# A change to a kernel

A Trainium2 kernel in Tile for eight cores. Each change is traced through the code before it is run; then its result is given, and at the end why.

## The inputs

From the reference program:

~~~python
D_MODEL = 1024
BATCH = 1
SEQ = 1024
DEPTH = 1
GRID_W = 64
MEM_LEN = 256
ML_HEADS = 4
ML_WIDTH = D_MODEL // 2
ML_DIM = ML_WIDTH // ML_HEADS
ML_CHUNK = 128
NA_HEADS = 8
NA_WIDTH = D_MODEL - ML_WIDTH
NA_DIM = NA_WIDTH // NA_HEADS
NA_ROWS = 8
NA_COLS = 16
XA_HEADS = 4
XA_DIM = D_MODEL // XA_HEADS
D_FF = 128 * ((8 * D_MODEL // 3 + 127) // 128)
IN_COLS = 4 * ML_WIDTH + 4 * ML_HEADS + 3 * NA_WIDTH
DN_ALPHA = (2.0 * DEPTH) ** 0.25
DN_BETA = (8.0 * DEPTH) ** -0.25
LN_EPS = 1e-5
kernel_name = "hybrid_mlstm_natten_encoder"
_drawn_inputs = setup_float32
def setup_float32(seed: int = 0) -> dict:
    key = jax.random.key(0)
    ks = jax.random.split(key, 28)
    L = DEPTH
    nrm = lambda k, shape: jax.random.normal(k, shape, jnp.float32)
    fb = jnp.linspace(3.0, 6.0, ML_HEADS, dtype=jnp.float32)
    f_fwd = 4 * ML_WIDTH + ML_HEADS
    f_bwd = 4 * ML_WIDTH + 3 * ML_HEADS
    b_in = 0.02 * nrm(ks[5], (L, IN_COLS))
    b_in = b_in.at[:, f_fwd:f_fwd + ML_HEADS].add(fb).at[:, f_bwd:f_bwd + ML_HEADS].add(fb)
    return {
        'x': nrm(ks[0], (BATCH, SEQ, D_MODEL)),
        'mem': nrm(ks[1], (BATCH, MEM_LEN, D_MODEL)),
        'ln_in_w': 1.0 + 0.02 * nrm(ks[2], (D_MODEL,)),
        'ln_in_b': 0.02 * nrm(ks[3], (D_MODEL,)),
        'w_in': nrm(ks[4], (L, D_MODEL, IN_COLS)) * D_MODEL ** -0.5,
        'b_in': b_in,
        'ml_norm_w': 1.0 + 0.02 * nrm(ks[6], (L, ML_WIDTH)),
        'na_rpb': 0.02 * nrm(ks[7], (L, NA_HEADS, 2 * NA_ROWS - 1, 2 * NA_COLS - 1)),
        'w_mix_out': nrm(ks[8], (L, D_MODEL, D_MODEL)) * (D_MODEL ** -0.5 * DN_BETA),
        'b_mix_out': 0.02 * nrm(ks[9], (L, D_MODEL)),
        'ln1_w': 1.0 + 0.02 * nrm(ks[10], (L, D_MODEL)),
        'ln1_b': 0.02 * nrm(ks[11], (L, D_MODEL)),
        'w_xq': nrm(ks[12], (L, D_MODEL, D_MODEL)) * D_MODEL ** -0.5,
        'w_xkv': nrm(ks[13], (L, D_MODEL, 2 * D_MODEL)) * D_MODEL ** -0.5,
        'w_xo': nrm(ks[14], (L, D_MODEL, D_MODEL)) * (D_MODEL ** -0.5 * DN_BETA),
        'b_xo': 0.02 * nrm(ks[15], (L, D_MODEL)),
        'ln2_w': 1.0 + 0.02 * nrm(ks[16], (L, D_MODEL)),
        'ln2_b': 0.02 * nrm(ks[17], (L, D_MODEL)),
        'w_up': nrm(ks[18], (L, D_MODEL, 2 * D_FF)) * D_MODEL ** -0.5,
        'b_up': 0.02 * nrm(ks[19], (L, 2 * D_FF)),
        'w_dw': nrm(ks[20], (L, 3, 2 * D_FF)) * 3.0 ** -0.5,
        'b_dw': 0.02 * nrm(ks[21], (L, 2 * D_FF)),
        'w_down': nrm(ks[22], (L, D_FF, D_MODEL)) * (D_FF ** -0.5 * DN_BETA),
        'b_down': 0.02 * nrm(ks[23], (L, D_MODEL)),
        'ln3_w': 1.0 + 0.02 * nrm(ks[24], (L, D_MODEL)),
        'ln3_b': 0.02 * nrm(ks[25], (L, D_MODEL)),
    }
def setup_float32(seed=0):
    import zlib
    import numpy as np
    out = dict(_drawn_inputs(seed))
    spreads = {}
    factors = {'ml_norm_w': 21.518,
     'na_rpb': 171.859,
     'b_mix_out': 11.62,
     'ln1_w': 2.793,
     'ln1_b': 2.737,
     'b_xo': 3.286,
     'ln2_w': 2.724,
     'ln2_b': 2.698,
     'b_up': 6.462,
     'b_dw': 6.243,
     'b_down': 13.011,
     'ln3_w': 23.203,
     'ln3_b': 22.851}
    for name, (base, spread) in spreads.items():
        noise = np.random.default_rng([zlib.crc32(name.encode()), seed]).standard_normal(out[name].shape)
        drawn = base * np.exp(spread * noise) if base else spread * noise
        out[name] = jnp.asarray(drawn.astype(out[name].dtype))
    for name, factor in factors.items():
        out[name] = (out[name] * factor).astype(out[name].dtype)
    return out
def setup_inputs():
    return {k: jnp.asarray(v).astype(jnp.bfloat16) for k, v in setup_float32(0).items()}
~~~

## The kernel

This version passes the check below. Parts that the changes do not touch are left out, as marked.

~~~python
from contextlib import ExitStack
import numpy as np
import ml_dtypes
from concourse import mybir, bass
from concourse.libnrt import PhysicalAddress, get_dma_mask_from_physical, logical_to_physical_core_id
A = mybir.AluOpType
AF = mybir.ActivationFunctionType
AX = mybir.AxisListType
BF = mybir.dt.bfloat16
F32 = mybir.dt.float32
GROUPS = [list(range(8))]
ALPHA = 2.0 ** 0.25
EPS = 1e-5
def input_shard_spec():
    ab = ("core_a", "core_b")
    al = ("core_a", "core_b", "hbm")
    return {
        "x": (None, al, None),
        "mem": (None, "hbm", None),
        "ml_norm_w": (None, ab),
        "na_rpb": (None, al, None, None),
        "w_xq": (None, None, ab),
        "w_xo": (None, ab, None),
    }
def kernel(tc, ins, outs):
# ... lines 26 to 29 left out
    hi = np.float32(ALPHA).astype(bf16)
    lo = (np.float64(ALPHA) - hi.astype(np.float64)).astype(bf16)
# ... lines 32 to 44 left out
    fl = np.zeros((128, 128))
# ... lines 46 to 58 left out
    NOSYNC = mybir.DependencyInfo(mybir.DependencyClass.NoSync, mybir.DependencyReason.DATA)
    SYNC = mybir.DependencyInfo(mybir.DependencyClass.Sync, mybir.DependencyReason.DATA)
    with (
# ... lines 62 to 65 left out
        tc.tile_pool(name="dr", bufs=1, space=bass.MemoryType.DRAM) as dr,
    ):
        ET = mybir.EngineType
        es.enter_context(tc.manual_schedule(engines={ET.PE, ET.Pool}))
        mix_stack = es.enter_context(ExitStack())
        mix = mix_stack.enter_context(tc.sbuf_pool(name="mix", bufs=1))
        T = lambda shape, dt, name: mix.tile(shape, dt, name=name)
        S = lambda shape, dt, name: sb.tile(shape, dt, name=name)
        def bank(name):
            return pp.tile([128, 512], F32, name=name, tag="bank")
        def bankb(name):
            return pp.tile([128, 8, 128], BF, name=name, tag="bank")
        def coll(pieces, stream=None, **kw):
            args = {} if stream is None else {"stream": stream}
            with tc.collective(
                replica_groups=GROUPS, shared_outs=[o for o, _ in pieces], sems=len(pieces), **args
            ) as cc:
                incs = []
                for (o, i), r in zip(pieces, cc.sems):
                    incs.append(cc.remote_dma_broadcast_einops(o, i, remote_sem=r, **kw))
                for (o, i), r, inc in zip(pieces, cc.sems, incs):
                    cc.wait_inc(r, inc, acquire=[o])
            return cc
        def chip(arm):
            rank = arm.logical % 8
            base = arm.logical - rank
            return rank, [logical_to_physical_core_id(base + r, arm.node_id_4, trn_type="TRN2") for r in range(8)]
        def to_partner(cc, dst, src):
            for arm in tc.SwitchCoreId([ET.Pool]):
                rank, phys = chip(arm)
                to = PhysicalAddress.from_phys(phys[rank ^ 1], node_id=arm.node_id_4)
                mask = get_dma_mask_from_physical(phys[rank], phys[rank ^ 1])
                cc.remote_dma(dst, src, remote_sem=cc.sems[0], pid=to.pnc, routing_id=to.rid, dma_engine_mask=mask)
                cc.wait_inc(
                    cc.sems[0], bin(get_dma_mask_from_physical(phys[rank ^ 1], phys[rank])).count("1"), acquire=[dst]
                )
# ... lines 102 to 112 left out
        rpd = dr.tile([15, 128], BF, name="rpd")
# ... lines 114 to 117 left out
        win = sb.tile([128, 8, 708], BF, name="win", tag="Aall")
# ... lines 119 to 123 left out
        HCOL = {0: 0, 1: 128, 2: 512, 3: 256}
        NCOL = {0: 384, 1: 448, 2: 640}
        def load_win(n):
            return nc.sync.dma_start(
                out=win[:, :, HCOL[n] : HCOL[n] + 128], in_=wi[:, :, ds(head * 128 + 512 * n, 128)]
            )
# ... lines 130 to 155 left out
        def rstd_of(var_ap, out_ap_, n):
            tmp = rot.tile([128, n], F32, name="rstd_tmp")
            nc.vector.tensor_scalar_add(tmp[:], var_ap, EPS)
            nc.gpsimd.tensor_tensor(out=out_ap_, in0=tmp[:], in1=nhalf[:, 0:n], op=A.pow)
        def ln_stats(quarters):
            st = rot.tile([128, 4, 6], F32, name="ln_st")
            mv = rot.tile([128, 2], F32, name="ln_mv")
            rs = rot.tile([128, 1], F32, name="ln_rs")
            nm = rot.tile([128, 1], F32, name="ln_nm")
            for c, part in enumerate(quarters):
                nc.vector.bn_stats(out=st[:, c, :], in_=part)
            nc.vector.bn_aggr(out=mv[:], in_=st[:, 0 : len(quarters), :])
            rstd_of(mv[:, 1:2], rs[:], 1)
            nc.vector.scalar_tensor_tensor(out=nm[:], in0=mv[:, 0:1], scalar=-1.0, in1=rs[:], op0=A.mult, op1=A.mult)
            return mv, rs, nm
        def layernorm_T(quarters, wcol, bcol, name, mid=None, warm=(0, 0), done=None):
            mv, rs, nm = ln_stats(quarters)
            xn = sb.tile([128, 1024], BF, name="xn_" + name, tag="xn")
# ... lines 174 to 186 left out
            h = sb.tile([128, 8, 128], BF, name="hT_" + name, tag="hTl", bufs=2)
# ... lines 188 to 204 left out
        def keep_warm(n):
            p = bank("warm")
            for _ in range(n):
                nc.tensor.matmul(p[:], lhsT=warm_src[:, 0:128], rhs=warm_src[:], start=True, stop=True)
        THREE = ((0, 512), (512, 768), (768, 1024))
        TWO = ((0, 512), (512, 1024))
        def resid_banks(hT_, bias_row, name, spans=THREE):
            ps = []
            for lo, hi in spans:
                p = bank(f"po_{name}{lo}")
                nc.tensor.matmul(p[:, 0 : hi - lo], lhsT=orow[:], rhs=bias_row[:, lo:hi], start=True, stop=False)
                for kk in range(lo // 128, hi // 128):
                    c0 = 128 * kk - lo
                    for w in (aih, ail):
                        nc.tensor.matmul(p[:, c0 : c0 + 128], lhsT=hT_[:, kk, :], rhs=w, start=False, stop=False)
                ps.append(p[:, 0 : hi - lo])
            return ps
        def resid_quarters(ps):
            return [ps[0][:, 0:256], ps[0][:, 256:512], ps[1], ps[2]]
        def accumulate(ps, terms, stop, spans=THREE):
            for p, (lo, hi) in zip(ps, spans):
                for n, (lhsT, rhs) in enumerate(terms):
                    nc.tensor.matmul(p, lhsT=lhsT, rhs=rhs[:, lo:hi], start=False, stop=(stop and n == len(terms) - 1))
        warm = S([1, 4], F32, "warm")
# ... lines 229 to 231 left out
        def load_vti(xi):
            pvin = bankb("pvin")
            nc.tensor.transpose(pvin[:, 0, 0:16], vin[:, :], idb[0:16, 0:16])
            cp = nc.vector.tensor_copy(out=vti[:], in_=pvin[:, 0, 0:16])
            tc.add_manual_dep(cp.ins, xi.ins.name, NOSYNC, reason="behind the statistics")
# ... lines 237 to 240 left out
        hT = [sb.tile([128, 8, 2, 128], BF, name=f"hTg{a}", tag=f"big{a}") for a in range(4)]
        c0 = coll([(hT[a][:], h0T[:, 2 * a : 2 * a + 2, :]) for a in range(4)], repeat="R p k t -> S p R k t")
        H = lambda r, k: hT[k // 2][:, r, k % 2, :]
        flag = S([128, 1], F32, "flag")
        fl_i = nc.gpsimd.memset(flag[:], 0.0)
        tc.add_manual_dep(fl_i.ins, c0.last_trigger.ins.name, NOSYNC, reason="behind the allgather")
# ... lines 247 to 249 left out
        def later(dma, inst=None):
            tc.add_manual_dep(dma.ins, (inst or fl_i).ins.name, SYNC, reason="behind the allgather")
        later(nc.sync.dma_start(out=btr[0:64], in_=toe))
        later(nc.sync.dma_start(out=btr[64:128], in_=toe))
        later(nc.sync.dma_start(out=cf[:], in_=c_f32[:, :, :]))
        later(nc.sync.dma_start(out=cna[:], in_=c_na[:, :]))
        later(load_win(1))
        later(nc.sync.dma_start(out=selt[:], in_=c_sel[ds(pid, 1), :, :].rearrange("a p n -> (a p) n")))
# ... lines 258 to 262 left out
        later(nc.sync.dma_start(out=vec[32:33, :], in_=ins["ml_norm_w"][:, :]))
        mem = T([128, 1024], BF, "mem")
        later(nc.sync.dma_start(out=mem[:], in_=ins["mem"][0]))
# ... lines 266 to 270 left out
        later(nc.sync.dma_start(out=wxk[:], in_=kv[:, :, ds(head * 256, 256)]))
        later(nc.sync.dma_start(out=wxq[:], in_=ins["w_xq"][0].rearrange("(k p) n -> p k n", p=128)))
        later(nc.sync.dma_start(out=wxv[:], in_=kv[:, :, ds(head * 256 + 1024, 256)]))
        later(nc.sync.dma_start(out=wxo[:], in_=ins["w_xo"][0].rearrange("(k p) n -> p k n", p=128)))
        vecf = S([10, 352], BF, "vecf")
        two = lambda nm: ins[nm][0].rearrange("(s c) -> s c", s=2)[:, ds(pid * 352, 352)]
        later(nc.sync.dma_start(out=vecf[0:2, :], in_=two("b_up")))
        later(nc.sync.dma_start(out=vecf[2:4, :], in_=two("b_dw")))
# ... lines 279 to 281 left out
        rows = {}
# ... lines 283 to 287 left out
        def behind_ln(op):
            tc.add_manual_dep(op.ins, ln_in_end[0].ins.name, NOSYNC, reason="behind the first layer norm")
# ... lines 290 to 332 left out
        oth = ds(4 - half * 4, 4)
        def proj_part(p, c0_, rsel, ks):
            for k in ks:
                nc.tensor.matmul(
                    p[:], lhsT=win[:, k, c0_ : c0_ + 128], rhs=hT[k // 2][:, rsel, k % 2, :], start=(k == 0), stop=(k == 7)
                )
        def proj(c0_, rsel, name):
            p = bank("pj_" + name)
            proj_part(p, c0_, rsel, range(8))
            return p
        p_n = [bank("pj_n0"), bank("pj_n1")]
        def v_part(a):
            for p, base, c0_ in ((pvr, half * 4, 512), (pwr, 4 - half * 4, 640)):
                for i in range(4):
                    for k in (2 * a, 2 * a + 1):
                        nc.tensor.matmul(
                            p(i), lhsT=hT[a][:, ds(base + i, 1), k % 2, :].rearrange("p a t -> p (a t)"),
                            rhs=win[:, k, c0_:708], start=False, stop=(k == 7), skip_group_check=True,
                        )
# ... lines 352 to 383 left out
        def na_max(pr):
            nm = rot.tile([128, 1], F32, name="na_nm")
            nc.vector.tensor_reduce(out=nm[:], in_=npS[pr][:], axis=AX.X, op=A.max, negate=True)
            P = nP[pr] = rot.tile([128, 512], BF, name="na_P")
            sm = rot.tile([128, 1], F32, name="na_sm")
            nc.scalar.activation(P[:], npS.pop(pr)[:], AF.Exp, bias=nm[:], accum_out=sm[:])
            nrc[pr] = sm
        def na_norm(pr):
            rc = rot.tile([128, 1], F32, name="na_rc")
            nc.vector.reciprocal(rc[:], nrc.pop(pr)[:])
            Pn = nPn[pr] = rot.tile([128, 512], BF, name="na_Pn")
            nc.vector.tensor_scalar(out=Pn[:], in0=nP.pop(pr)[:], scalar1=rc[:], scalar2=None, op0=A.mult)
        def na_t(pr):
            pT = bankb("pT")
            Pn = nPn.pop(pr)
            for m in range(4):
                nc.tensor.transpose(pT[:, m, :], Pn[:, 128 * m : 128 * m + 128], idb)
            PT = nPT[pr] = rot.tile([128, 4, 128], BF, name="na_PT")
            nc.scalar.copy(PT[:], pT[:, 0:4, :])
        pOs = {}
        def na_o(pr):
# ... lines 405 to 408 left out
            PT = nPT.pop(pr)
# ... lines 410 to 422 left out
        wf, wb = [], []
        def ml_own(i):
# ... lines 425 to 427 left out
            df = rot.tile([128, 512], BF, name="d_f")
            if i < 3:
                nc.scalar.activation(df[:, c0 + 128 : 512], mb[:, 0, c0 + 128 : 512], AF.Exp, bias=gs[:, i : i + 1], scale=-1.0)
            if i > 0:
                nc.scalar.activation(df[:, 0:c0], mb[:, 1, 0:c0], AF.Exp, bias=gs[:, 4 + i : 5 + i], scale=-1.0)
            tf = T([128, 512], BF, f"w_f{i}")
            tb_ = T([128, 2, 128], BF, f"w_b{i}")
            if i < 3:
                nc.vector.tensor_tensor(out=tf[:, c0 + 128 : 512], in0=pS[:, c0 + 128 : 512], in1=df[:, c0 + 128 : 512], op=A.mult)
            if i > 0:
                nc.vector.tensor_tensor(out=tf[:, 0:c0], in0=pS[:, 0:c0], in1=df[:, 0:c0], op=A.mult)
            nc.vector.tensor_tensor(
                out=tb_[:], in0=pS[:, c0 : c0 + 128].unsqueeze(1).broadcast_to([128, 2, 128]), in1=dd[:, :, i, :], op=A.mult
            )
            wf.append(tf)
            wb.append(tb_)
        for a in range(4):
            if a == 3:
                v_part(a)
            for c in range(2):
                proj_part(p_n[c], 384, slice(4 * c, 4 * c + 4), (2 * a, 2 * a + 1))
            if a < 3:
                v_part(a)
# ... lines 451 to 462 left out
        sp = T([128, 2, 8], F32, "g_sp")
        nc.scalar.activation(sp[:], fx, AF.Softplus, scale=-1.0)
        nc.scalar.activation(warm[:, 3:4], sp[0:1, 0, 0:1], AF.Exp)
        nc.vector.tensor_tensor_scan(
            out=pre[:, 0, 1:9], data0=sp[:, 0, :], data1=z8[:], initial=0.0, op0=A.add, op1=A.add
        )
        nc.vector.tensor_tensor_scan(
            out=pre[:, 1, 0:8][:, ::-1], data0=sp[:, 1, ::-1], data1=z8[:], initial=0.0, op0=A.add, op1=A.add
        )
        for c in range(2):
            cs_ = slice(512 * c, 512 * c + 512)
            nc.scalar.activation(nkT[:, cs_], p_n[c][64:128, :], AF.Identity, bias=bcol[64:128, 3:4])
            nc.vector.tensor_scalar(
                out=nqT[:, cs_], in0=p_n[c][0:64, :], scalar1=bcol[0:64, 3:4], scalar2=0.125, op0=A.add, op1=A.mult
            )
        p_k = bank("pj_k")
        proj_part(p_k, 128, own, range(4))
        pA = bank("pA")
        for d_, tri in ((0, trif), (1, trib)):
            nc.tensor.matmul(pA[:, 8 * d_ : 8 * d_ + 8], lhsT=tri, rhs=sp[:, d_, :], start=True, stop=False)
# ... lines 483 to 486 left out
        nc.vector.tensor_tensor(
            out=g[:].rearrange("p (d b) -> p d b", d=2), in0=pA[:, 0:16].rearrange("p (d b) -> p d b", d=2), in1=igt, op=A.add
        )
        gs = T([128, 16], F32, "gs")
# ... lines 491 to 501 left out
        for d_ in range(2):
            nc.gpsimd.tensor_tensor(
                out=md[:, d_], in0=gs[:, 4 * d_ : 4 * d_ + 4].unsqueeze(2).broadcast_to([128, 4, 128]),
                in1=msk[:, d_, :].unsqueeze(1).broadcast_to([128, 4, 128]), op=A.subtract,
# ... lines 506 to 508 left out
        for j in range(2):
            nc.scalar.copy(vaug[:, 2 * j : 2 * j + 2, 0:128], pvv[j][:, :, 0:128])
        nc.scalar.activation(mkT[:], p_k[:], AF.Identity, bias=bcol[:, 1:2])
        na_s(0)
        pX = bank("pX")
        for n in range(2):
            nc.tensor.transpose(pX[:, 128 * n : 128 * n + 128], xm[:, n : n + 1].broadcast_to([128, 128]), idf)
        pg = [bank("pgb0"), bank("pgb1")]
        for d_ in range(2):
            for i in range(4):
# ... lines 519 to 526 left out
        for d_ in range(2):
            nc.vector.tensor_scalar(
                out=ini[:, d_ : d_ + 1], in0=xb[:, 0:1], scalar1=selt[:, 1 - d_ : 2 - d_], scalar2=0.0, op0=A.mult, op1=A.max
            )
        ninx = T([128, 1], F32, "ninx")
        nc.vector.tensor_scalar(out=ninx[:], in0=xb[:, 1:2], scalar1=0.0, scalar2=-1.0, op0=A.max, op1=A.mult)
        inx = T([128, 1], F32, "inx")
        nc.vector.tensor_tensor(out=inx[:], in0=ini[:, 0:1], in1=ini[:, 1:2], op=A.max)
        ex = T([128, 4], F32, "ex")
        nc.scalar.activation(ex[:], gs[:, 12:16], AF.Exp, bias=ninx[:])
        vx = T([128, 4, 130], BF, "vx")
        nc.gpsimd.tensor_tensor(out=vx[:], in0=vaug[:], in1=ex[:].unsqueeze(2).broadcast_to([128, 4, 130]), op=A.mult)
        na_max(0)
        na_s(1)
        p_q = proj(0, own, "q")
        nc.scalar.activation(mqT[:], p_q[:], AF.Identity, bias=bq[:], scale=dh)
        pko = bankb("pko")
        for b in range(4):
# ... lines 545 to 550 left out
        def diag(d_):
            nc.gpsimd.tensor_tensor(
                out=md[:, d_], in0=md[:, d_], in1=mb[:, d_, :].rearrange("p (a b) -> p a b", a=4), op=A.subtract
            )
            nc.scalar.activation(
                dd[:, d_].rearrange("p a b -> p (a b)"), md[:, d_].rearrange("p a b -> p (a b)"), AF.Exp
            )
# ... lines 558 to 567 left out
        mrow = T([8, 128], F32, "mrow")
        nc.sync.dma_start(out=mrow[:], in_=mb[0:1, :, :].rearrange("o d (b t) -> o (d b) t", b=4))
        ml_own(0)
        ml_own(1)
        qx = T([128, 512], BF, "qx")
        nc.scalar.activation(
            qx[:], mb[:].rearrange("p d t -> p (d t)")[:, ds(512 - half * 512, 512)], AF.Exp, bias=inx[:], scale=-1.0
        )
        nc.vector.tensor_tensor(out=qx[:], in0=qx[:], in1=mqT[:], op=A.mult)
        na_t(0)
        ml_own(2)
        nc.gpsimd.tensor_copy(out=nve[:, :, 1, :], in_=nve[:, :, 0, :])
        nc.gpsimd.tensor_copy(out=nvo[0:64], in_=nve[64:128, 0:7])
        nc.gpsimd.tensor_copy(out=nvo[64:128], in_=nve[0:64, 1:8])
        na_norm(1)
        na_s(2)
        pC = bank("pC")
        for b in range(4):
            nc.tensor.matmul(pC[:, 0:129], lhsT=ko[:, b, :], rhs=vx[:, b, 0:129], start=(b == 0), stop=(b == 3))
        Cs = T([128, 130], BF, "Cs")
        nc.vector.tensor_copy(out=Cs[:, 0:129], in_=pC[:, 0:129])
        to_partner(cc_partner, Cx[:, 0:129], Cs[:, 0:129])
        partner.__exit__(None, None, None)
        flag_c = S([128, 1], F32, "flag_c")
        fl_c = nc.gpsimd.memset(flag_c[:], 0.0)
        wout = T([128, 8, 1024], BF, "wout")
        later(nc.sync.dma_start(out=wout[:], in_=ins["w_mix_out"][0].rearrange("(k p) n -> p k n", p=128)), fl_c)
        wup = S([128, 8, 704], BF, "wup")
        wu = ins["w_up"][0].rearrange("(k p) n -> p k n", p=128)
        later(nc.sync.dma_start(out=wup[:, :, 0:352], in_=wu[:, :, ds(pid * 352, 352)]), fl_c)
        later(nc.sync.dma_start(out=wup[:, :, 352:704], in_=wu[:, :, ds(pid * 352 + 2816, 352)]), fl_c)
        ml_own(3)
        na_max(2)
# ... lines 601 to 604 left out
        th = T([128, 512], BF, "th")
        nc.scalar.activation(th[:], p_o[:], AF.Tanh, bias=hb[:], scale=0.5)
        na_norm(2)
        na_max(3)
        pc = bank("pc")
        nc.tensor.transpose(pc[:, 0:8], mrow[:, :], idf[0:8, 0:8])
        na_t(2)
# ... lines 612 to 616 left out
        nc.vector.tensor_tensor(out=ems[:], in0=pc[:, 0:8].rearrange("p (b a) -> p a b", b=2), in1=ems[:], op=A.subtract)
        nc.scalar.activation(ems[:], ems[:], AF.Exp, scale=-1.0)
        vt = S([128, 33], F32, "vt")
        pvt = bankb("pvt2")
# ... lines 621 to 624 left out
        th1 = T([128, 512], BF, "th1")
        nc.gpsimd.tensor_scalar(out=th1[:], in0=th[:], scalar1=1.0, scalar2=wm[:], op0=A.add, op1=A.mult)
        hm = T([128, 4, 128], F32, "hm")
        st4 = T([128, 4, 6], F32, "st4")
# ... lines 629 to 632 left out
        def ml_acc(tb):
            pc_ = accs[tb] = bank("pacc")
            acc = pc_[:, 0:258].rearrange("p (a b) -> p a b", a=2)
            cs_ = slice(128 * tb, 128 * tb + 128)
            vv = lambda i: vaug[:, i, 0:129]
            kw = dict(stop=False, skip_group_check=True)
            nc.tensor.matmul(acc[:, 0, :], lhsT=wb[tb][:, 0, :], rhs=vv(tb), start=True, **kw)
            nc.tensor.matmul(acc[:, 1, :], lhsT=wb[tb][:, 1, :], rhs=vv(tb), start=False, **kw)
            for i in range(4):
                if i != tb:
                    nc.tensor.matmul(acc[:, 0 if i < tb else 1, :], lhsT=wf[i][:, cs_], rhs=vv(i), start=False, **kw)
        for tb in range(4):
            ml_acc(tb)
# ... lines 646 to 656 left out
        na_max(5)
        A2 = lambda tb: accs[tb][:, 0:258].rearrange("p (a b) -> p a b", a=2)
        dn = T([128, 4, 2], F32, "dn")
        hf = T([128, 4, 128], F32, "hf")
        for tb in range(4):
            nc.vector.scalar_tensor_tensor(
                out=dn[:, tb], in0=A2(tb)[:, :, 128], scalar=-1.0, in1=ems[:, tb, :], op0=A.mult, op1=A.max
            )
        for tb in range(4):
# ... lines 666 to 669 left out
        for tb in range(4):
            nc.vector.scalar_tensor_tensor(
                out=hm[:, tb, :], in0=A2(tb)[:, 1, 0:128], scalar=dn[:, tb, 1:2], in1=hf[:, tb, :], op0=A.mult, op1=A.add
            )
        for tb in range(4):
# ... lines 675 to 690 left out
        def wq_transposed(dt):
            pwt = bankb("pwt")
            for k in range(8):
                nc.tensor.transpose(pwt[:, k, :], wxq[:, k, 128 * dt : 128 * dt + 128], idb)
            nc.scalar.copy(wqT[:, dt], pwt[:])
        kT = T([128, 2, 128], BF, "xkT")
        vT = T([128, 2, 128], BF, "xvT")
        def kvproj(w, p):
            for dt in range(2):
                for k in range(8):
                    nc.tensor.matmul(
                        p[:, 128 * dt : 128 * dt + 128], lhsT=w[:, k, 128 * dt : 128 * dt + 128],
                        rhs=memT[:, k, :], start=(k == 0), stop=(k == 7),
                    )
# ... lines 705 to 709 left out
        for tb in range(4):
            nc.vector.tensor_scalar(
                out=hn[:, tb, :], in0=hm[:, tb, :], scalar1=mv4[:, tb, 0:1], scalar2=rs4[:, tb : tb + 1],
                op0=A.subtract, op1=A.mult,
            )
        wq_transposed(1)
        pk = bank("pk")
        kvproj(wxk, pk)
        nc.vector.tensor_scalar(
            out=kT[:].rearrange("p a b -> p (a b)"), in0=pk[:, 0:256], scalar1=1.0 / 16.0, scalar2=None, op0=A.mult
        )
        pvx = bank("pvx")
        kvproj(wxv, pvx)
        nc.vector.tensor_copy(out=vT[:].rearrange("p a b -> p (a b)"), in_=pvx[:, 0:256])
# ... lines 724 to 729 left out
        nc.vector.tensor_tensor(
            out=send_m[:, own, :], in0=th1[:].rearrange("p (a b) -> p a b", a=4), in1=pH[:, 0:4, :], op=A.mult
        )
        recv_m = T([128, 8, 128], BF, "recv_m")
        recv_n = T([128, 8, 128], BF, "recv_n")
        coll([(recv_m[:], send_m[:])], stream="m", rearrange="R p S f -> S p R f")
        Aall = sb.tile([128, 8, 8, 128], BF, name="Aall", tag="Aall")
        Ball = S([128, 8, 1024], BF, "Ball")
        Ac = T([128, 8, 128], BF, "Ac")
        Bc = T([128, 1024], BF, "Bc")
        def a_half(c):
            p = bank("pa")
            for kk in range(4):
                for dt in range(2):
                    nc.tensor.matmul(
                        p[:, 128 * kk : 128 * kk + 128], lhsT=wqT[:, dt, 4 * c + kk, :], rhs=kT[:, dt, :],
                        start=(dt == 0), stop=(dt == 1),
                    )
            half_ = slice(4 * c, 4 * c + 4)
            dst = Ac[:, half_, :].rearrange("p a b -> p (a b)")
            if c:
                nc.vector.tensor_copy(out=dst, in_=p[:])
            else:
                nc.scalar.copy(dst, p[:])
        na_t(7)
        na_o(6)
        na_o(7)
        coll([(recv_n[:], send_n[:])], stream="n", rearrange="R p S f -> S p R f")
        a_half(0)
        a_half(1)
        coll([(Aall[:], Ac[:])], stream="a", repeat="R p k m -> S p R k m")
        vf = S([128, 3, 10], F32, "vf")
        pvf = bankb("pvf")
        for i in range(3):
            n = 128 if i < 2 else 96
            nc.tensor.transpose(pvf[0:n, i, 0:10], vecf[:, 128 * i : 128 * i + n], idb[0:10, 0:10])
        for i in range(3):
            n = 128 if i < 2 else 96
            nc.vector.tensor_copy(out=vf[0:n, i, :], in_=pvf[0:n, i, 0:10])
        ps = resid_banks(h0T, rows["b_mix_out"], "mix")
        accumulate(
            ps,
            [(recv_m[:, ds(quarter + 2 * h, 1), :].rearrange("p a t -> p (a t)"), wout[:, h, :]) for h in range(4)],
            False,
        )
        yT = T([128, 4, 128], BF, "yT")
        v = recv_n[:].rearrange("p (h a) t -> p h a t", a=2)
        nc.vector.tensor_tensor(out=yT[:], in0=v[:, :, 0, :], in1=v[:, :, 1, :], op=A.add)
        accumulate(ps, [(yT[:, h, :], wout[:, 4 + h, :]) for h in range(4)], True)
        def prepare_b(xi):
            for c in range(2):
                p = bank("pb")
                for dt in range(2):
                    nc.tensor.matmul(
                        p[:], lhsT=vT[:, dt, :], rhs=wxo[:, dt, 512 * c : 512 * c + 512], start=(dt == 0), stop=(dt == 1)
                    )
                if c:
                    nc.vector.tensor_copy(out=Bc[:, 512 * c : 512 * c + 512], in_=p[:])
                else:
                    nc.scalar.copy(Bc[:, 512 * c : 512 * c + 512], p[:])
            coll([(Ball[:], Bc[:])], stream="b", repeat="R p n -> S p R n")
        h1T = layernorm_T(
            resid_quarters(ps), lambda k: vt[:, k : k + 1], lambda k: vt[:, 8 + k : 9 + k], "1", mid=prepare_b, warm=(2, 0)
        )
        flag2 = S([128, 1], F32, "flag2")
        fl2 = nc.gpsimd.memset(flag2[:], 0.0)
        mix_stack.close()
        late = es.enter_context(tc.sbuf_pool(name="late", bufs=1, reuse_waits="tile"))
        T = lambda shape, dt, name: late.tile(shape, dt, name=name)
        wdn = [T([128 if i < 2 else 96, 8, 1024], BF, f"wdn{i}") for i in range(3)]
        wd = ins["w_down"][0].rearrange("(r q) n -> q r n", q=352)
        def load_wdn(i, fl):
            n = 128 if i < 2 else 96
            for c in range(2):
                later(nc.sync.dma_start(
                    out=wdn[i][:, 4 * c : 4 * c + 4], in_=wd[128 * i : 128 * i + n, 4 * c : 4 * c + 4, :]), fl)
        load_wdn(0, fl2)
        w3 = T([128, 1024], BF, "w3")
        b3 = T([128, 1024], BF, "b3")
        PxT = T([128, 8, 128], BF, "PxT")
        pP = {}
        pxh = {}
        E, Px, sm = {}, {}, {}
        def xa_s(hh):
            pxh[hh] = bank("pxs")[:, 0:256]
            for k in range(8):
                nc.tensor.matmul(
                    pxh[hh], lhsT=h1T[:, k, :], rhs=Aall[:, 2 * hh : 2 * hh + 2, k, :], start=(k == 0), stop=(k == 7)
                )
        def xa_exp(hh):
            nm = rot.tile([128, 1], F32, name="xa_nm")
            nc.vector.tensor_reduce(out=nm[:], in_=pxh[hh], axis=AX.X, op=A.max, negate=True)
            sm[hh] = rot.tile([128, 1], F32, name="xa_sm")
            E[hh] = rot.tile([128, 256], BF, name="xa_E")
            nc.scalar.activation(E[hh][:], pxh[hh], AF.Exp, bias=nm[:], accum_out=sm[hh][:])
        def xa_norm(hh):
            nc.vector.reciprocal(sm[hh][:], sm[hh][:])
            Px[hh] = rot.tile([128, 256], BF, name="xa_P")
            nc.vector.tensor_scalar(out=Px[hh][:], in0=E[hh][:], scalar1=sm[hh][:], scalar2=None, op0=A.mult)
        def xa_t(hh):
            pP[hh] = bankb("pP")
            for m in range(2):
                nc.tensor.transpose(pP[hh][:, m, :], Px[hh][:, 128 * m : 128 * m + 128], idb)
        def xa_e(hh):
            src = pP[hh][:, 0:2, :]
            if hh % 2:
                nc.scalar.copy(PxT[:, 2 * hh : 2 * hh + 2, :], src)
            else:
                nc.vector.tensor_copy(out=PxT[:, 2 * hh : 2 * hh + 2, :], in_=src)
        for hh in range(4):
            xa_s(hh)
            xa_exp(hh)
            if hh:
                xa_norm(hh - 1)
        ps = resid_banks(h1T, rows["b_xo"], "xa")
        xa_norm(3)
        for hh in range(4):
            xa_t(hh)
            xa_e(hh)
        for ks in ((0, 4), (4, 8)):
            accumulate(ps, [(PxT[:, k, :], Ball[:, k, :]) for k in range(*ks)], ks[1] == 8)
        h2T = layernorm_T(resid_quarters(ps), lambda k: vt[:, 16 + k : 17 + k], lambda k: vt[:, 24 + k : 25 + k], "2", warm=(8, 5))
        hg = [sb.tile([128, 8, 2, 128], BF, name=f"h2g{a}", tag=f"big{a}") for a in range(4)]
        coll([(hg[a][:], h2T[:, 2 * a : 2 * a + 2, :]) for a in range(4)], stream="h", repeat="R p k t -> S p R k t")
        ps = resid_banks(h2T, rows["b_down"], "dn", TWO)
        flag3 = S([128, 1], F32, "flag3")
        fl3 = nc.gpsimd.memset(flag3[:], 0.0)
        load_wdn(1, fl3)
        load_wdn(2, fl3)
        later(nc.sync.dma_start(out=w3[:], in_=ins["ln3_w"][0:1, :].broadcast_to([128, 1024])), fl3)
        later(nc.sync.dma_start(out=b3[:], in_=ins["ln3_b"][0:1, :].broadcast_to([128, 1024])), fl3)
        hs = {}
        for s in range(2):
            for i in range(3):
                t = T([128, 1026], BF, f"ffn_h{s}{i}")
                nc.gpsimd.memset(t[:, 0:1], 0.0)
                nc.gpsimd.memset(t[:, 1025:1026], 0.0)
                hs[s, i] = t
        nc.scalar.activation(warm[:, 0:1], h2T[0:1, 0, 0:1], AF.Gelu)
        wb1 = T([128, 2, 3], F32, "wb1")
        for s in range(2):
            for i in range(3):
                n = 128 if i < 2 else 96
                nc.vector.tensor_tensor(
                    out=wb1[0:n, s, i : i + 1], in0=vf[0:n, i, 6 + s : 7 + s], in1=vf[0:n, i, s : s + 1], op=A.mult
                )
        nn = lambda i: 128 if i < 2 else 96
        tap = lambda s, i, t: vf[0 : nn(i), i, 4 + 2 * t + s : 5 + 2 * t + s]
        hsrc = lambda s, i, c, t: hs[s, i][0 : nn(i), 512 * c + t : 512 * c + t + 512]
        pu, cva = {}, {}
        ysend = [T([nn(i), 8, 128], BF, f"ysend{i}") for i in range(3)]
        recv_y = [T([nn(i), 8, 128], BF, f"recv_y{i}") for i in range(3)]
        def up_mm(s, i, c, ks):
            if ks[0] == 0:
                pu[s, i, c] = bank("pu")
            n = nn(i)
            c0 = 352 * s + 128 * i
            for k in ks:
                nc.tensor.matmul(
                    pu[s, i, c][0:n, :], lhsT=wup[:, k, c0 : c0 + n], rhs=hg[k // 2][:, 4 * c : 4 * c + 4, k % 2, :],
                    start=(k == 0), stop=(k == 7),
                )
        def evac(s, i, c):
            n = nn(i)
            p = pu.pop((s, i, c))
            nc.scalar.activation(
                hs[s, i][0:n, 1 + 512 * c : 513 + 512 * c], p[0:n, :], AF.Identity, bias=vf[0:n, i, s : s + 1]
            )
            a0 = cva[s, i, c] = late.tile([128, 512], F32, name="cv_a", bufs=8)
            nc.scalar.activation(a0[0:n, :], p[0:n, :], AF.Identity, bias=wb1[0:n, s, i : i + 1], scale=tap(s, i, 1))
        def conv_dve(i, c):
            for t in (0, 2):
                for s in range(2):
                    a0 = cva[s, i, c]
                    nc.vector.scalar_tensor_tensor(
                        out=a0[0 : nn(i), :], in0=hsrc(s, i, c, t), scalar=tap(s, i, t), in1=a0[0 : nn(i), :],
                        op0=A.mult, op1=A.add,
                    )
        def glu(i, c):
            n = nn(i)
            ge = rot.tile([128, 512], BF, name="ffn_ge")
            nc.scalar.activation(ge[0:n, :], cva[0, i, c][0:n, :], AF.Gelu, bias=vf[0:n, i, 2:3])
            nc.vector.scalar_tensor_tensor(
                out=ysend[i][:, 4 * c : 4 * c + 4, :].rearrange("p a b -> p (a b)"), in0=cva[1, i, c][0:n, :],
                scalar=vf[0:n, i, 3:4], in1=ge[0:n, :], op0=A.add, op1=A.mult,
            )
        def send_y(i):
            coll([(recv_y[i][:], ysend[i][:])], stream=f"y{i}", rearrange="R p S f -> S p R f")
        quad = lambda i: [(s, i, c) for c in range(2) for s in range(2)]
        for a in range(4):
            for q in quad(0):
                up_mm(*q, (2 * a, 2 * a + 1))
        for q in quad(0):
            evac(*q)
        for q in quad(1)[:2]:
            up_mm(*q, range(8))
        conv_dve(0, 0)
        for q in quad(1)[2:]:
            up_mm(*q, range(8))
        evac(*quad(1)[0])
        evac(*quad(1)[1])
        conv_dve(0, 1)
        glu(0, 0)
        glu(0, 1)
        send_y(0)
        for q in quad(2)[:2]:
            up_mm(*q, range(8))
        evac(*quad(1)[2])
        evac(*quad(1)[3])
        conv_dve(1, 0)
        conv_dve(1, 1)
        for q in quad(2)[2:]:
            up_mm(*q, range(8))
        for q in quad(2)[:2]:
            evac(*q)
        glu(1, 0)
        for q in quad(2)[2:]:
            evac(*q)
        glu(1, 1)
        send_y(1)
        og = sb.tile([128, 8, 1024], BF, name="og", tag="Aall")
        nc.gpsimd.memset(og[:], 0.0)
        for c in range(2):
            conv_dve(2, c)
            glu(2, c)
        send_y(2)
        for i in range(3):
            accumulate(ps, [(recv_y[i][:, r, :], wdn[i][:, r, :]) for r in range(8)], i == 2, TWO)
        mv, rs, nm = ln_stats(ps)
        xn3 = T([128, 512], BF, "xn3")
        ob = T([128, 1024], BF, "ob")
        t0 = T([128, 512], F32, "ln3_t")
        cols = [slice(256 * q, 256 * q + 256) for q in range(4)]
        halves = [slice(0, 512), slice(512, 1024)]
        nc.vector.scalar_tensor_tensor(
            out=t0[:], in0=ps[0], scalar=mv[:, 0:1], in1=w3[:, 0:512], op0=A.subtract, op1=A.mult
        )
        for q in range(2):
            nc.scalar.activation(xn3[:, cols[q]], ps[1][:, cols[q]], AF.Identity, bias=nm[:], scale=rs[:])
        for q in range(2):
            nc.vector.scalar_tensor_tensor(
                out=ob[:, cols[q]], in0=t0[:, cols[q]], scalar=rs[:], in1=b3[:, cols[q]], op0=A.mult, op1=A.add
            )
        for q in range(2):
            nc.vector.tensor_tensor(out=xn3[:, cols[q]], in0=xn3[:, cols[q]], in1=w3[:, cols[2 + q]], op=A.mult)
            nc.vector.tensor_tensor(out=ob[:, cols[2 + q]], in0=xn3[:, cols[q]], in1=b3[:, cols[2 + q]], op=A.add)
        flow = [(0, 1, 4, cols[0]), (1, 4, 8, cols[0]), (2, 1, 4, cols[1]), (3, 4, 8, cols[1]),
                (4, 1, 4, halves[1]), (5, 4, 8, cols[2]), (6, 4, 8, cols[3])]
        with tc.collective(replica_groups=GROUPS, shared_outs=[og[:]], sems=7, stream="o") as cc:
            for arm in tc.SwitchCoreId([ET.Pool]):
                rank, phys = chip(arm)
                mask = [get_dma_mask_from_physical(p, phys[0]) for p in phys]
                to = PhysicalAddress.from_phys(phys[0], node_id=arm.node_id_4)
                if rank == 0:
                    cc.wait_entry_barrier(synchronizes=[og[:]])
                for n, lo, hi, q in flow:
                    if lo <= rank < hi:
                        cc.remote_dma(
                            og[:, rank, q], ob[:, q], remote_sem=cc.sems[n],
                            pid=to.pnc, routing_id=to.rid, dma_engine_mask=mask[rank],
                        )
                    if rank == 0:
                        cc.wait_inc(
                            cc.sems[n], sum(bin(m).count("1") for m in mask[lo:hi]), acquire=[og[:, lo:hi, q]]
                        )
        ov = out_ap.rearrange("(r p) n -> p r n", p=128)
        for q in halves:
            nc.scalar.dma_start(out=ov[:, 0, q], in_=ob[:, q])
        for n, lo, hi, q in flow:
            nc.sync.dma_start(out=ov[:, lo:hi, q], in_=og[:, lo:hi, q])
~~~

## The check

Each version is built for the chip and then run in the instruction-level simulator with its race detector on. The run must end, and the outputs must be finite and agree with the reference within bounds. A version can fail by a data race, a semaphore race, a deadlock, NaN or inf, wrong values, a read of memory that it has not written, or a refusal by the build. The simulator fills memory that was never written with NaN and refuses most reads of bytes that still belong to an earlier tile. Tile gives a tile its slot at its first write; tiles of one tag take their slots in the order in which the code first writes them, while other ready work may be reordered; a deadlock over slots is found when the kernel is built.

## Change 1, to the kernel above

~~~diff
--- before.py
+++ after.py
@@ -766,6 +766,13 @@
         for i in range(3):
             n = 128 if i < 2 else 96
             nc.vector.tensor_copy(out=vf[0:n, i, :], in_=pvf[0:n, i, 0:10])
+        vpx = S([128, 2, 5], F32, "vpx")
+        for s in range(2):
+            nc.gpsimd.tensor_copy(out=vpx[64 * s : 64 * s + 64, 0, :], in_=vf[0:64, 2, s::2])
+            for c in range(2):
+                nc.gpsimd.tensor_copy(
+                    out=vpx[64 * c + 32 * s : 64 * c + 32 * s + 32, 1, :], in_=vf[64:96, 2, s::2]
+                )
         ps = resid_banks(h0T, rows["b_mix_out"], "mix")
         accumulate(
             ps,
@@ -793,16 +800,29 @@
         )
         flag2 = S([128, 1], F32, "flag2")
         fl2 = nc.gpsimd.memset(flag2[:], 0.0)
+        wpx = S([128, 8, 192], BF, "wpx")
+        for n, lo, hi in ((0, 256, 320), (128, 320, 352)):
+            nc.gpsimd.tensor_copy(
+                out=wpx[:, :, n : n + 2 * (hi - lo)].rearrange("p k (s c) -> p k s c", s=2),
+                in_=wup[:].rearrange("p k (s c) -> p k s c", s=2)[:, :, :, lo:hi],
+            )
         mix_stack.close()
         late = es.enter_context(tc.sbuf_pool(name="late", bufs=1, reuse_waits="tile"))
         T = lambda shape, dt, name: late.tile(shape, dt, name=name)
-        wdn = [T([128 if i < 2 else 96, 8, 1024], BF, f"wdn{i}") for i in range(3)]
+        wdn = [T([128, 8 if i < 2 else 6, 1024], BF, f"wdn{i}") for i in range(3)]
         wd = ins["w_down"][0].rearrange("(r q) n -> q r n", q=352)
         def load_wdn(i, fl):
-            n = 128 if i < 2 else 96
+            if i < 2:
+                for c in range(2):
+                    later(nc.sync.dma_start(
+                        out=wdn[i][:, 4 * c : 4 * c + 4], in_=wd[128 * i : 128 * i + 128, 4 * c : 4 * c + 4, :]), fl)
+                return
             for c in range(2):
+                later(nc.sync.dma_start(out=wdn[2][0:96, 3 * c : 3 * c + 3], in_=wd[256:352, 3 * c : 3 * c + 3, :]), fl)
+            for j in range(2):
                 later(nc.sync.dma_start(
-                    out=wdn[i][:, 4 * c : 4 * c + 4], in_=wd[128 * i : 128 * i + n, 4 * c : 4 * c + 4, :]), fl)
+                    out=wdn[2][96:128, 3 * j : 3 * j + 3],
+                    in_=wd[256:352, 6 + j, :].rearrange("(b q) n -> q b n", q=32)), fl)
         load_wdn(0, fl2)
         w3 = T([128, 1024], BF, "w3")
         b3 = T([128, 1024], BF, "b3")
@@ -854,107 +874,132 @@
         ps = resid_banks(h2T, rows["b_down"], "dn", TWO)
         flag3 = S([128, 1], F32, "flag3")
         fl3 = nc.gpsimd.memset(flag3[:], 0.0)
+        load_wdn(2, fl3)
         load_wdn(1, fl3)
-        load_wdn(2, fl3)
         later(nc.sync.dma_start(out=w3[:], in_=ins["ln3_w"][0:1, :].broadcast_to([128, 1024])), fl3)
         later(nc.sync.dma_start(out=b3[:], in_=ins["ln3_b"][0:1, :].broadcast_to([128, 1024])), fl3)
-        hs = {}
+        hs = {(s, i): T([128, 1026], BF, f"ffn_h{s}{i}") for s in range(2) for i in range(2)}
+        hp = T([128, 1026], BF, "ffn_hp")
+        hx = T([128, 514], BF, "ffn_hx")
+        for t in (*hs.values(), hp):
+            nc.gpsimd.memset(t[:, 0:1], 0.0)
+            nc.gpsimd.memset(t[:, 1025:1026], 0.0)
+        nc.gpsimd.memset(hx[0:64, 0:1], 0.0)
+        nc.gpsimd.memset(hx[64:128, 513:514], 0.0)
+        og = sb.tile([128, 8, 1024], BF, name="og", tag="Aall")
+        nc.gpsimd.memset(og[:], 0.0)
+        nc.scalar.activation(warm[:, 0:1], h2T[0:1, 0, 0:1], AF.Gelu)
+        par = {}
         for s in range(2):
-            for i in range(3):
-                t = T([128, 1026], BF, f"ffn_h{s}{i}")
-                nc.gpsimd.memset(t[:, 0:1], 0.0)
-                nc.gpsimd.memset(t[:, 1025:1026], 0.0)
-                hs[s, i] = t
-        nc.scalar.activation(warm[:, 0:1], h2T[0:1, 0, 0:1], AF.Gelu)
-        wb1 = T([128, 2, 3], F32, "wb1")
-        for s in range(2):
-            for i in range(3):
-                n = 128 if i < 2 else 96
-                nc.vector.tensor_tensor(
-                    out=wb1[0:n, s, i : i + 1], in0=vf[0:n, i, 6 + s : 7 + s], in1=vf[0:n, i, s : s + 1], op=A.mult
-                )
-        nn = lambda i: 128 if i < 2 else 96
-        tap = lambda s, i, t: vf[0 : nn(i), i, 4 + 2 * t + s : 5 + 2 * t + s]
-        hsrc = lambda s, i, c, t: hs[s, i][0 : nn(i), 512 * c + t : 512 * c + t + 512]
+            for i in range(2):
+                par[s, i] = vf[:, i, s::2]
+        par["p"], par["x"] = vpx[:, 0, :], vpx[:, 1, :]
+        wb1 = T([128, 6], F32, "wb1")
+        wb = {}
+        for n, (key, v) in enumerate(par.items()):
+            wb[key] = wb1[:, n : n + 1]
+            nc.vector.tensor_tensor(out=wb[key], in0=v[:, 3:4], in1=v[:, 0:1], op=A.mult)
         pu, cva = {}, {}
-        ysend = [T([nn(i), 8, 128], BF, f"ysend{i}") for i in range(3)]
-        recv_y = [T([nn(i), 8, 128], BF, f"recv_y{i}") for i in range(3)]
-        def up_mm(s, i, c, ks):
+        ysend = [T([128 if i < 2 else 96, 8, 128], BF, f"ysend{i}") for i in range(3)]
+        recv_y = [T([128, 8, 128], BF, f"recv_y{i}") for i in range(3)]
+        def up_mm(key, c, ks):
             if ks[0] == 0:
-                pu[s, i, c] = bank("pu")
-            n = nn(i)
-            c0 = 352 * s + 128 * i
+                pu[key, c] = bank("pu")
             for k in ks:
-                nc.tensor.matmul(
-                    pu[s, i, c][0:n, :], lhsT=wup[:, k, c0 : c0 + n], rhs=hg[k // 2][:, 4 * c : 4 * c + 4, k % 2, :],
-                    start=(k == 0), stop=(k == 7),
-                )
-        def evac(s, i, c):
-            n = nn(i)
-            p = pu.pop((s, i, c))
-            nc.scalar.activation(
-                hs[s, i][0:n, 1 + 512 * c : 513 + 512 * c], p[0:n, :], AF.Identity, bias=vf[0:n, i, s : s + 1]
-            )
-            a0 = cva[s, i, c] = late.tile([128, 512], F32, name="cv_a", bufs=8)
-            nc.scalar.activation(a0[0:n, :], p[0:n, :], AF.Identity, bias=wb1[0:n, s, i : i + 1], scale=tap(s, i, 1))
-        def conv_dve(i, c):
+                if key == "p":
+                    w = wpx[:, k, 0:128]
+                elif key == "x":
+                    w = wpx[:, k, 128:192]
+                else:
+                    w = wup[:, k, 352 * key[0] + 128 * key[1] : 352 * key[0] + 128 * key[1] + 128]
+                tok = lambda c: hg[k // 2][:, 4 * c : 4 * c + 4, k % 2, :]
+                if key == "x":
+                    for cc in range(2):
+                        nc.tensor.matmul(
+                            pu[key, c][64 * cc : 64 * cc + 64, :], lhsT=w, rhs=tok(cc), start=(k == 0), stop=(k == 7)
+                        )
+                else:
+                    nc.tensor.matmul(pu[key, c][:], lhsT=w, rhs=tok(c), start=(k == 0), stop=(k == 7))
+        def pad(key):
+            return hp if key == "p" else hx if key == "x" else hs[key]
+        def evac(key, c):
+            p = pu.pop((key, c))
+            nc.scalar.activation(pad(key)[:, 1 + 512 * c : 513 + 512 * c], p[:], AF.Identity, bias=par[key][:, 0:1])
+            a0 = cva[key, c] = late.tile([128, 512], F32, name="cv_a", bufs=8)
+            nc.scalar.activation(a0[:], p[:], AF.Identity, bias=wb[key], scale=par[key][:, 3:4])
+        def conv_dve(keys, c):
             for t in (0, 2):
-                for s in range(2):
-                    a0 = cva[s, i, c]
+                for key in keys:
+                    a0 = cva[key, c]
                     nc.vector.scalar_tensor_tensor(
-                        out=a0[0 : nn(i), :], in0=hsrc(s, i, c, t), scalar=tap(s, i, t), in1=a0[0 : nn(i), :],
-                        op0=A.mult, op1=A.add,
+                        out=a0[:], in0=pad(key)[:, 512 * c + t : 512 * c + t + 512], scalar=par[key][:, 2 + t : 3 + t],
+                        in1=a0[:], op0=A.mult, op1=A.add,
                     )
+        def gate(i, c, g, u, rows):
+            ge = rot.tile([128, 512], BF, name="ffn_ge")
+            (gk, gc, gr), (uk, uc, ur) = g, u
+            nc.scalar.activation(ge[ur, :], cva[gk, gc][gr, :], AF.Gelu, bias=par[gk][gr, 1:2])
+            nc.vector.scalar_tensor_tensor(
+                out=ysend[i][rows, 4 * c : 4 * c + 4, :].rearrange("p a b -> p (a b)"), in0=cva[uk, uc][ur, :],
+                scalar=par[uk][ur, 1:2], in1=ge[ur, :], op0=A.add, op1=A.mult,
+            )
+        sl = slice
         def glu(i, c):
-            n = nn(i)
-            ge = rot.tile([128, 512], BF, name="ffn_ge")
-            nc.scalar.activation(ge[0:n, :], cva[0, i, c][0:n, :], AF.Gelu, bias=vf[0:n, i, 2:3])
-            nc.vector.scalar_tensor_tensor(
-                out=ysend[i][:, 4 * c : 4 * c + 4, :].rearrange("p a b -> p (a b)"), in0=cva[1, i, c][0:n, :],
-                scalar=vf[0:n, i, 3:4], in1=ge[0:n, :], op0=A.add, op1=A.mult,
-            )
+            gate(i, c, ((0, i), c, sl(0, 128)), ((1, i), c, sl(0, 128)), sl(0, 128))
+        def glu_p(c):
+            gate(2, c, ("p", c, sl(0, 64)), ("p", c, sl(64, 128)), sl(0, 64))
+        def glu_x(c):
+            gate(2, c, ("x", 0, sl(64 * c, 64 * c + 32)), ("x", 0, sl(64 * c + 32, 64 * c + 64)), sl(64, 96))
         def send_y(i):
-            coll([(recv_y[i][:], ysend[i][:])], stream=f"y{i}", rearrange="R p S f -> S p R f")
-        quad = lambda i: [(s, i, c) for c in range(2) for s in range(2)]
+            n = 128 if i < 2 else 96
+            coll([(recv_y[i][0:n], ysend[i][:])], stream=f"y{i}", rearrange="R p S f -> S p R f")
+        both = lambda i: [(0, i), (1, i)]
+        quad = lambda i: [((s, i), c) for c in range(2) for s in range(2)]
         for a in range(4):
-            for q in quad(0):
+            for q in quad(0)[:3]:
                 up_mm(*q, (2 * a, 2 * a + 1))
-        for q in quad(0):
+        for q in quad(0)[:2]:
             evac(*q)
+        up_mm(*quad(0)[3], range(8))
+        conv_dve(both(0), 0)
+        evac(*quad(0)[2])
+        evac(*quad(0)[3])
+        glu(0, 0)
+        conv_dve(both(0), 1)
+        glu(0, 1)
+        send_y(0)
+        for c in range(2):
+            up_mm("p", c, range(8))
+            evac("p", c)
+        up_mm("x", 0, range(8))
+        evac("x", 0)
+        nc.gpsimd.tensor_copy(out=hx[0:64, 513:514], in_=hx[64:128, 1:2])
+        nc.gpsimd.tensor_copy(out=hx[64:128, 0:1], in_=hx[0:64, 512:513])
+        for c in range(2):
+            conv_dve(["p"], c)
+            glu_p(c)
+        conv_dve(["x"], 0)
+        glu_x(0)
+        glu_x(1)
+        send_y(2)
         for q in quad(1)[:2]:
             up_mm(*q, range(8))
-        conv_dve(0, 0)
+            evac(*q)
+        conv_dve(both(1), 0)
+        glu(1, 0)
         for q in quad(1)[2:]:
             up_mm(*q, range(8))
-        evac(*quad(1)[0])
-        evac(*quad(1)[1])
-        conv_dve(0, 1)
-        glu(0, 0)
-        glu(0, 1)
-        send_y(0)
-        for q in quad(2)[:2]:
-            up_mm(*q, range(8))
-        evac(*quad(1)[2])
-        evac(*quad(1)[3])
-        conv_dve(1, 0)
-        conv_dve(1, 1)
-        for q in quad(2)[2:]:
-            up_mm(*q, range(8))
-        for q in quad(2)[:2]:
             evac(*q)
-        glu(1, 0)
-        for q in quad(2)[2:]:
-            evac(*q)
+        conv_dve(both(1), 1)
         glu(1, 1)
         send_y(1)
-        og = sb.tile([128, 8, 1024], BF, name="og", tag="Aall")
-        nc.gpsimd.memset(og[:], 0.0)
-        for c in range(2):
-            conv_dve(2, c)
-            glu(2, c)
-        send_y(2)
-        for i in range(3):
-            accumulate(ps, [(recv_y[i][:, r, :], wdn[i][:, r, :]) for r in range(8)], i == 2, TWO)
+        for j in range(2):
+            for b in range(3):
+                nc.gpsimd.tensor_copy(
+                    out=recv_y[2][96:128, 3 * j + b, :], in_=recv_y[2][32 * b : 32 * b + 32, 6 + j, :]
+                )
+        for i, n in ((0, 8), (2, 6), (1, 8)):
+            accumulate(ps, [(recv_y[i][:, r, :], wdn[i][:, r, :]) for r in range(n)], i == 1, TWO)
         mv, rs, nm = ln_stats(ps)
         xn3 = T([128, 512], BF, "xn3")
         ob = T([128, 1024], BF, "ob")
~~~

### Trace

1. Hunks in order.
 - After `vf`: adds `vpx` [128,2,5] F32 in `sb`, filled by six Pool copies.
 - After `fl2`: adds `wpx` [128,8,192] BF in `sb`, filled by two Pool copies from `wup`.
 - `wdn[2]` becomes [128,6,1024], with new DMAs, and loads 2 and 1 swap.
 - The FFN block: `hs` covers only i = 0, 1, with new `hp` and `hx`. `og` (tag `Aall`) moves up. Parameters move to `par` and `wb`. `up_mm`, `evac`, `conv_dve` and `gate` are keyed, and the phase order is rewritten.
 - The tail: six Pool copies into `recv_y[2][96:128]`, and accumulation in the order 0, 2, 1.

2. `vpx`. `vecf` rows 0:2 hold `b_up` and 2:4 hold `b_dw`; the old `tap` puts tap t at column 4+2t+s. So `s::2` gives b_up, b_dw, tap 0, tap 1, tap 2. The new uses `[:,0:1]`, `[:,1:2]`, `[:,2+t:3+t]` and `[:,3:4]` fit that. Slice 0 has gate columns 256..319 on 0:64 and value columns on 64:128. Slice 1 has 320..351 at 64c+32s. Only `vf[0:96,2]` is read, and that is written for n = 96. The operands are SBUF, so Pool may take them. These indices agree.

3. `wpx`. `wup` splits as (s c) with c = 352, as its two DMAs load it. n=0 takes 256:320, filling 0:64 and 64:128; n=128 takes 320:352, filling 128:160 and 160:192. `up_mm` reads 0:128 for "p" and 128:192 for "x". Both are fully written, and in the same row order as `vpx`.

4. Space. `sb` gains about 3,112 bytes. In the later pool `wdn[2]` shrinks by 4,096 bytes and the padded rows by 1,024. The total cannot be formed, since other tiles are in lines left out.

5. `wdn[2]`. Rows 0:96 take r = 0..5. Rows 96:128 at 3j+b take `wd[256+32b+q, 6+j]`. The tail copies `recv_y[2][32b:32b+32, 6+j]` into `[96:128, 3j+b]`: first (0,0) to slot 0, last (1,2) to slot 5. Lhs and rhs match, and all 128 partitions of r = 0..5 are written. These Pool copies follow `send_y(2)` in Pool's manual order, and the `acquire` on `recv_y[2][0:96]` precedes them.

6. PSUM for "x". Two groups share one bank, each with `start=(k == 0)`. Does the second start clear the first group's bits? Their outputs are partitions 0:64 and 64:128. The Trainium skill's PSUM page measures the clear as bank × written quadrants, so quadrants 0–1 and 2–3 stay apart. They are column tiles, not row tiles, so the row-tile collision does not apply.

7. `gate`. For "p", Gelu reads 0:64 and writes `ge[64:128]`; the following vector op reads `cva` and `ge` at 64:128 with its scalar there too. For "x", all inputs start at 32 or 96. The skill's VectorE page ties the hang to two SBUF inputs starting in different quadrants; here they start in the same one. Writing `ysend[2]` at 0:64 or 64:96 matches weight rows 256..351.

8. `og` earlier. It takes the `Aall` slot, whose last readers are the `xa_s` matmuls, emitted well before. Remote writes into it still wait for the entry barrier of the collective opened with `shared_outs=[og[:]]`. No cycle appears.

9. Slots. `cv_a` has `bufs=8` for ten tiles. The ninth is the first evac of `quad(1)`, needing the first tile, whose last read is `glu(0, 0)`, emitted earlier. The name `wb` is rebound only after `ml_acc` has run.

10. Halo of "p" and "x". Both "p" evacs come before `conv_dve(["p"], c)`. In `hx`, token 511 is column 512 of 0:64 and token 512 is column 1 of 64:128; the two copies carry them to `[64:128,0]` and `[0:64,513]` before `conv_dve(["x"], 0)`. The outer edges are memset. So the halo is complete for these keys.

11. Halo of `both(0)`. The new order is: `evac` of `quad(0)[:2]`, then `up_mm(*quad(0)[3], range(8))`, then `conv_dve(both(0), 0)`, then `evac(*quad(0)[2])` and `evac(*quad(0)[3])`. `quad(0)` is ((0,0),0), ((1,0),0), ((0,0),1), ((1,0),1), so only c = 0 has been evacuated when the conv is emitted.
 `evac` with c = 0 writes `1 + 512 * c : 513 + 512 * c`, columns 1..512. The memsets write columns 0 and 1025. `conv_dve` with c = 0 reads `512 * c + t : 512 * c + t + 512`: t = 0 gives 0..511, all written; t = 2 gives 2..513.
 Column 513 is token 512, first written by the c = 1 evac. Could dependency tracking reorder the two? The read is traced first, so the later evac becomes a write after a read and must follow it. Tile keeps the traced order on the overlapping byte range.

12. The removed order: the old code ran `for q in quad(0): evac(*q)` for all four before `conv_dve(0, 0)`, and for i = 1 evacuated `quad(1)[2]` and `[3]` before `conv_dve(1, 0)`. That ordering is gone. `conv_dve(both(1), 0)` likewise precedes the evacs of `quad(1)[2:]`, so the same column is missing for i = 1.

13. What lies in column 513? `hs` tiles are in `late`, opened after `mix_stack.close()`. Nothing in the new version writes that column beforehand, so it is either never-written memory or bytes of an earlier tile. The check treats both as a faulty read. Were it let through as fill, NaN would enter `cva` for token 511 and spread through `glu`.

14. Forecast: the earliest certain fault is the t = 2 read of `hs[(0,0)]` column 513 in `conv_dve(both(0), 0)`, on every schedule and core. NaN downstream is secondary. The remaining places close, apart from the space total. The expected failure is a read of unwritten or foreign bytes.

Verdict before the run: it reads memory that it has not written, or goes out of bounds (chance of passing: 4 in 100).

### Result

The version read memory that it had not written, or went out of bounds.

~~~text
concourse.bass_interp.WorkerFailure: Worker process crashed during simulation: 1 (exit code 1), 2 (exit code 1), 3 (exit code 1), 4 (exit code 1), 5 (exit code 1), 6 (exit code 1), 7 (exit code 1), 8 (exit code 1)
Worker 1 raised RuntimeError: Attempt to read data for sbuf tensor ffn_h00_2388 (id: 216) accessed memory that's potentially conflicting with
- mkT_447 (line 72, id: 70)
(The other workers' errors are in this exception's `raised`, and on stderr.)
~~~

## Trying a fix

Steps 11 and 13 found it: `ffn_h00` is `hs[0, 0]`, whose column 513 `conv_dve(both(0), 0)` reads before `evac(*quad(0)[2])` writes it, over bytes of `mkT`. Step 12 names the twin in `both(1)`. Both c = 1 evacuations must precede each c = 0 convolution.

~~~diff
--- before.py
+++ after.py
@@ -962,7 +962,7 @@
             evac(*q)
         up_mm(*quad(0)[3], range(8))
-        conv_dve(both(0), 0)
         evac(*quad(0)[2])
         evac(*quad(0)[3])
+        conv_dve(both(0), 0)
         glu(0, 0)
         conv_dve(both(0), 1)
@@ -986,9 +986,9 @@
             up_mm(*q, range(8))
             evac(*q)
-        conv_dve(both(1), 0)
-        glu(1, 0)
         for q in quad(1)[2:]:
             up_mm(*q, range(8))
             evac(*q)
+        conv_dve(both(1), 0)
+        glu(1, 0)
         conv_dve(both(1), 1)
         glu(1, 1)
~~~

Column 513 of all four `hs` tiles is now written before the t = 2 read. No tile is added. The `cv_a` tiles number eleven for eight slots, but tiles nine to eleven reuse tiles of `quad(0)`, whose last readers `glu(0, 0)` and `glu(0, 1)` stand earlier. The matrix multiplications keep their order, so bank use should close. The remaining risk is a fault further on that the crash hid, in the packed "x" path or the final Pool copies; it looks small. Chance of passing: 84 in 100.

The patched version passed the check.

The run confirms that the column is written before it is read; it was not run on a chip. The patch cures the fault for i = 0 and i = 1, but no run tested either hunk alone. "Both c = 1 evacuations must precede each c = 0 convolution" is too strong: tap 0 reads columns 0 to 511, and tap 2 needs only its own key's c = 1 evac.

## Why change 1 failed

The rule comes from the code's indices and from the check, which refuses a read of bytes that still belong to an earlier tile: in a padded tile, each column that a tap reads must be written by a memset, an evac or a copy traced before it.

The kernel before the change was protected by `for q in quad(0): evac(*q)` before `conv_dve(0, 0)`.

By the code, a chip would use whatever bytes lay at column 513 in place of token 512, giving wrong values at token 511 (not run).

The trace in hindsight. The forecast was right. Step 11 decided it, and step 14 named the right read. Step 9 is false twice. It says "`bufs=8` for ten tiles", but the evacs make 4 for `quad(0)`, 2 for "p", 1 for "x" and 4 for `quad(1)`: eleven. It also says "The ninth is the first evac of `quad(1)`", but that one is the eighth; the ninth is the second. Its release reasoning still holds. Step 7's "For "x", all inputs start at 32 or 96" holds for the vector op only: the Gelu inputs there start at 0 or 64, which does not touch the rule about two SBUF inputs of one vector op. Step 13 left never-written memory or an earlier tile open; the message settles the latter. Step 12's second fault, at i = 1, follows from the same indices; the patched version mends it too, and no run shows it by itself. Step 4's total rests on left-out lines, but the patched version was built and passed, and the patch adds no tile, so the space sufficed.

To carry over. When a chunked convolution is moved earlier among its evacuations, compute the first and last columns each tap reads and find the writes of all its columns before it; here tap 2 of chunk 0 needs the first column of chunk 1.
